# A change to a kernel

A Trainium2 kernel in Tile for eight cores. Each change is traced through the code before it is run; then its result is given, and at the end why.

## The inputs

From the reference program:

~~~python
D_MODEL = 1024
BATCH = 1
SEQ = 2048
DEPTH = 1
GRID_W = 64
CTX_LEN = 256
N_HEADS_A = 8
HEAD_DIM_A = 128
WIDTH_A = N_HEADS_A * HEAD_DIM_A
QKV_CONV = 3
CHUNK = 64
WIDTH_B = 1024
N_GROUPS_B = 8
CONV_B = 3
N_DIR = 2
SPLIT_SIZES = (3 * WIDTH_A, WIDTH_A, 2 * N_DIR * N_HEADS_A, WIDTH_B, WIDTH_B, WIDTH_B, WIDTH_B, D_MODEL, D_MODEL)
IN_COLS = sum(SPLIT_SIZES)
DN_ALPHA = (2.0 * DEPTH) ** 0.25
DN_BETA = (8.0 * DEPTH) ** -0.25
LN_EPS = 1e-5
RMS_EPS = 1e-6
L2_EPS = 1e-6
kernel_name = "hybrid_gdn_shortconv_dit_block"
_first_inputs = setup_float32
~~~

The reference program's inputs, by name, type and shape, before any split over the cores:

~~~text
x: bfloat16 [1, 2048, 1024]
c: bfloat16 [1, 1024]
ctx: bfloat16 [1, 256, 1024]
c_ctx: bfloat16 [1024]
w_mod: bfloat16 [1, 1024, 3072]
b_mod: bfloat16 [1, 3072]
w_in: bfloat16 [1, 1024, 10272]
b_in: bfloat16 [1, 10272]
conv_qkv_w: bfloat16 [1, 3, 3072]
a_log: bfloat16 [1, 2, 8]
dt_bias: bfloat16 [1, 2, 8]
o_norm_w: bfloat16 [1, 128]
conv_b_w: bfloat16 [1, 3, 1024]
conv_b_b: bfloat16 [1, 1024]
w_a: bfloat16 [1, 1024, 1024]
w_b: bfloat16 [1, 1024, 1024]
w_out: bfloat16 [1, 1024, 1024]
ln_g: bfloat16 [1, 1024]
ln_b: bfloat16 [1, 1024]
~~~

## The kernel

This version passes the check below. Parts that the changes do not touch are left out, as marked.

~~~python
import math
import concourse.bass as bass
import concourse.tile as tile
from concourse import mybir
BF = mybir.dt.bfloat16
F32 = mybir.dt.float32
ACTF = mybir.ActivationFunctionType
ALU = mybir.AluOpType
GROUP = [list(range(8))]
LN_EPS = 1e-5
RMS_EPS = 1e-6
L2_EPS = 1e-6
ALPHA = 2.0 ** 0.25
def input_shard_spec():
    return {"w_mod": (None, None, ("core_a", "core_b", "hbm"))}
def kernel(tc, ins, outs):
    nc = tc.nc
    out = outs[0]
    x, c, ctx, c_ctx = ins["x"], ins["c"], ins["ctx"], ins["c_ctx"]
    w_mod, b_mod, w_in, b_in = ins["w_mod"], ins["b_mod"], ins["w_in"], ins["b_in"]
    conv_qkv_w, a_log, dt_bias = ins["conv_qkv_w"], ins["a_log"], ins["dt_bias"]
    o_norm_w, conv_b_w, conv_b_b = ins["o_norm_w"], ins["conv_b_w"], ins["conv_b_b"]
    w_a, w_b, w_out, ln_g, ln_b = ins["w_a"], ins["w_b"], ins["w_out"], ins["ln_g"], ins["ln_b"]
    V, A, P, G, SY = nc.vector, nc.scalar, nc.tensor, nc.gpsimd, nc.sync
# ... lines 25 to 27 left out
    NOSYNC = mybir.DependencyInfo(mybir.DependencyClass.NoSync, mybir.DependencyReason.DATA)
    es = ExitStack()
    with es:
        const = es.enter_context(tc.sbuf_pool(name="const", bufs=1))
        big = es.enter_context(tc.sbuf_pool(name="big", bufs=1))
        wst = es.enter_context(tc.sbuf_pool(name="wst", bufs=4))
        tmp = es.enter_context(tc.sbuf_pool(name="tmp", bufs=2))
        psB = es.enter_context(tc.psum_pool(name="psB", bufs=2))
        psG = es.enter_context(tc.psum_pool(name="psG", bufs=2))
        psR = es.enter_context(tc.psum_pool(name="psR", bufs=2))
# ... lines 38 to 40 left out
        def next_phase(name):
            i = A.preload_act_table_set(name)
            for q in phases[-1]:
                tc.add_manual_dep(i.ins, q.name, NOSYNC, reason="act table order")
            phases.append([i.ins])
        def ph(i):
            tc.add_manual_dep(i.ins, phases[-1][0].name, NOSYNC, reason="act table order")
            phases[-1].append(i.ins)
            return i
        LNEXP, SILU = "natural_log_exp_and_others", "silu_and_others"
        next_phase(LNEXP)
        esM = ExitStack()
        pm = esM.enter_context(tc.sbuf_pool(name="pm", bufs=1, side="right"))
        esA = ExitStack()
        pa = esA.enter_context(tc.sbuf_pool(name="pa", bufs=1))
        prm0 = const.tile([32, 128], BF, name="prm0")
        prm = const.tile([128, 128], BF, name="prm")
        onesb = const.tile([128, 128], BF, name="onesb")
        ident = const.tile([128, 128], BF, name="ident")
# ... lines 60 to 62 left out
        xo = pa.tile([128, 2, 1024], BF, name="xo")
        co = pa.tile([32, 1024], BF, name="co")
        wm = wst.tile([128, 8, 384], BF, name="wm", tag="wB")
        wA = pa.tile([128, 8, 4, 128], BF, name="wA")
        wab32 = const.tile([128, 8, 32], BF, name="wab32")
        al_b = const.tile([128, 2, 8], BF, name="al_b")
        dt_b = const.tile([128, 2, 8], BF, name="dt_b")
        bab_b = const.tile([128, 4, 8], BF, name="bab_b")
        A.dma_start(out=prm0[0:8, :], in_=c[0, :].rearrange("(r f) -> r f", f=128))
        SY.dma_start(out=xo[:, 0], in_=x[0, ds((pid + (pid // 4) * 8) * 128, 128), :])
        A.dma_start(out=prm0[8:16, :], in_=c_ctx[:].rearrange("(r f) -> r f", f=128))
        SY.dma_start(out=co[:], in_=ctx[0, ds(pid * 32, 32), :])
        A.dma_start(out=prm0[16:19, :], in_=b_mod[0, ds(pid * 384, 384)].rearrange("(r f) -> r f", f=128))
        SY.dma_start(out=wm[:], in_=w_mod[0].rearrange("(k p) n -> p k n", p=128))
        SY.dma_start(out=xo[:, 1], in_=x[0, ds((pid + 4) * 128, 128), :])
        G.dma_start(out=prm[33:81, :], in_=b_in[0, 4128:10272].rearrange("(r f) -> r f", f=128))
        G.dma_start(out=prm[19:23, :], in_=b_in[0, 0:4096].rearrange("(s c) -> s c", c=1024)[:, ds(pid * 128, 128)])
        G.dma_start(out=prm[23:32, :], in_=conv_qkv_w[0].rearrange("i (s c) -> (i s) c", c=1024)[:, ds(pid * 128, 128)])
        G.dma_start(out=prm[32:33, :], in_=o_norm_w[:, :])
        G.dma_start(out=prm[81:105, :], in_=conv_b_w[0].rearrange("i (r f) -> (i r) f", f=128))
        G.dma_start(out=prm[105:113, :], in_=conv_b_b[0, :].rearrange("(r f) -> r f", f=128))
        G.dma_start(out=al_b[:], in_=a_log[0].flatten().partition_broadcast(128).rearrange("p (d h) -> p d h", h=8))
        G.dma_start(out=dt_b[:], in_=dt_bias[0].flatten().partition_broadcast(128).rearrange("p (d h) -> p d h", h=8))
        G.dma_start(out=bab_b[:], in_=b_in[0, 4096:4128].partition_broadcast(128).rearrange("p (j h) -> p j h", h=8))
        segw = lambda s: w_in[0, :, 4128 + s * 1024:4128 + (s + 1) * 1024]
        def wload(src, h, after=None):
            w = wst.tile([128, 8, 512], BF, name="wB", tag="wB")
            if after is not None:
                V.tensor_copy(w[0:1, 0, 0:1], after)
            SY.dma_start(out=w[:], in_=src[:, h * 512:h * 512 + 512].rearrange("(k p) n -> p k n", p=128))
            return w
# ... lines 94 to 97 left out
        ones_ms = const.tile([128, 128], BF, name="ones_ms")
        onesf = const.tile([128, 128], F32, name="onesf")
        ut = const.tile([128, 128], F32, name="ut")
        lt = const.tile([128, 128], F32, name="lt")
        sel = const.tile([128, 3, 128], BF, name="sel")
        masks = const.tile([128, 3, 128], BF, name="masks")
        mbd = const.tile([128, 4, 32], BF, name="mbd")
        E16 = const.tile([128, 16, 32], BF, name="E16")
# ... lines 106 to 112 left out
        R6 = const.tile([128, 12, 128], BF, name="R6")
        G.memset(R6[:], 0.0)
        mneg = const.tile([128, 4, 128], BF, name="mneg")
        zb_ = pa.tile([128, 2, 128], BF, name="zb_")
# ... lines 117 to 119 left out
        s8 = pa.tile([128, 16, 8], BF, name="s8")
        s32 = pa.tile([128, 4, 32], BF, name="s32")
        def same(dst, nb, B):
            G.affine_select(dst[:], onesb[:].rearrange("p (b f) -> p b f", f=B), [[-B, nb], [0, B]], ALU.is_ge, 0.0, base=0, channel_multiplier=1)
            G.affine_select(dst[:], dst[:], [[B, nb], [0, B]], ALU.is_ge, 0.0, base=B - 1, channel_multiplier=-1)
# ... lines 125 to 132 left out
        e1 = pa.tile([128, 32], F32, name="e1")
        V.tensor_reduce(e1[:], ident[:].rearrange("p (b f) -> p f b", f=32), mybir.AxisListType.X, ALU.add)
        V.tensor_copy(E16[:], e1[:].unsqueeze(1).to_broadcast([128, 16, 32]))
        epsln = const.tile([128, 4], F32, name="eps")
# ... lines 137 to 140 left out
        def ln_stats(src, np_, nm):
            st = tmp.tile([128, 2, 6], F32, name="st", tag="st")
            for i in range(2):
                V.bn_stats(st[:np_, i, :], src[:, i * 512:(i + 1) * 512])
            mv = tmp.tile([128, 4], F32, name="mv", tag="mv")
            V.bn_aggr(mv[:np_, 0:2], st[:np_])
            ph(A.activation(mv[:np_, 2:3], mv[:np_, 1:2], ACTF.Ln, bias=epsln[:np_, 0:1]))
            ph(A.activation(mv[:np_, 3:4], mv[:np_, 2:3], ACTF.Exp, scale=-0.5))
            return mv
        nTO = pa.tile([128, 8, 160], BF, name="nTO")
        nTM = pa.tile([128, 8, 128], BF, name="nTM")
        nO = pa.tile([128, 8, 8, 160], BF, name="nO")
        nM = pm.tile([128, 8, 8, 128], BF, name="nM")
        n_sb = pa.tile([128, 3, 1024], BF, name="n_sb")
        def normed(i, src, np_, mv):
            V.tensor_scalar(n_sb[:np_, i, :], src, mv[:np_, 0:1], mv[:np_, 3:4], ALU.subtract, ALU.mult)
            pt = psR.tile([128, 8, 128], BF, name="pt", tag="r")
            for k in range(8):
                P.transpose(pt[:, k, :np_], n_sb[:np_, i, k * 128:(k + 1) * 128], ident[:np_, :np_])
            return pt
        def gather(dst, src, stream):
            with tc.collective(replica_groups=GROUP, shared_outs=[dst[:]], sems=1, stream=stream) as cc:
                (recv,) = cc.sems
                inc = cc.remote_dma_broadcast_einops(dst[:], src[:], remote_sem=recv, repeat="R p k t -> S p R k t")
                cc.wait_inc(recv, inc, acquire=[dst[:]])
        ET = mybir.EngineType
        with tc.manual_schedule(engines={ET.DVE, ET.Activation, ET.PE}):
            mvO = ln_stats(xo[:, 0, :], 128, 0)
            pp = psG.tile([128, 128], BF, name="pp", tag="g")
            P.transpose(pp[:, 0:19], prm0[0:19, :], ident[0:19, 0:19])
            pcm = const.tile([128, 32], F32, name="pcm")
            V.tensor_copy(pcm[:, 0:19], pp[:, 0:19])
            sc_e = const.tile([128, 16], F32, name="sc_e")
# ... lines 174 to 177 left out
            scb = const.tile([128, 8, 2], BF, name="scb")
            V.tensor_mul(scb[:].rearrange("p k j -> p j k"), sc_e[:].rearrange("p (j k) -> p j k", j=2),
                         pcm[:, 0:16].rearrange("p (j k) -> p j k", j=2))
            mps = psG.tile([128, 3, 2], F32, name="mps", tag="g")
# ... lines 182 to 184 left out
            modT = const.tile([128, 3, 2], F32, name="modT")
            modi = V.tensor_add(modT[:], mps[:], pcm[:, 16:19].unsqueeze(2).to_broadcast([128, 3, 2]))
            mod = const.tile([128, 8, 3, 2], F32, name="mod")
# ... lines 188 to 203 left out
        pp = psG.tile([128, 128], BF, name="pp", tag="g")
        P.transpose(pp[:], prm[:], ident[:])
        pc = const.tile([128, 128], F32, name="pc")
        V.tensor_copy(pc[:], pp[:])
        pch = const.tile([128, 80], F32, name="pch")
        V.tensor_scalar(pch[:], pc[:, 33:113], 0.5, None, ALU.mult)
        sc1 = const.tile([128, 8, 2], F32, name="sc1")
        V.tensor_scalar(sc1[:], modf[:, 8:16, :], 1.0, None, ALU.add)
        shb = const.tile([128, 8, 2], BF, name="shb")
        V.tensor_copy(shb[:], modf[:, 0:8, :])
        wab = const.tile([128, 8, 4], BF, name="wab")
        late = lambda i: tc.add_manual_dep(i.ins, modi.ins.name, NOSYNC, reason="startup order")
        late(V.tensor_copy(wab[:].unsqueeze(3), wab32[:].rearrange("p k (j h) -> p k j h", h=8)[:, :, :, ds(pid, 1)]))
        sml = const.tile([128, 8], F32, name="sml")
# ... lines 218 to 222 left out
        def colblocks(src, mov, fn, after=None):
            for h in range(2):
                w = src[h] if isinstance(src, list) else wload(src, h, after)
                for j in range(0, 4, 2):
                    ps = psB.tile([128, 2, 256], F32, name="ps", tag="mm")
                    for jj in range(2):
                        for k in range(8):
                            P.matmul(ps[:, jj], w[:, k, (j + jj) * 128:(j + jj + 1) * 128], mov[:, k, :], start=(k == 0), stop=(k == 7))
                    with tc.high_priority():
                        fn(4 * h + j, ps)
        bia = lambda s, j: pc[:, 33 + s * 8 + j:34 + s * 8 + j]
        biah = lambda s, j: pch[:, s * 8 + j:s * 8 + j + 1]
        zsB = big.tile([128, 8, 256], BF, name="zsB", tag="zsB")
        tg = [big.tile([128, 8, 256], BF, name=f"tg{i}") for i in range(2)]
        wX = pm.tile([128, 8, 4, 128], BF, name="wX")
        wC = pa.tile([128, 8, 3, 128], BF, name="wC")
        wabm = const.tile([128, 2, 8, 4], BF, name="wabm")
# ... lines 240 to 245 left out
        bps = psG.tile([128, 4, 2], F32, name="bps", tag="g")
# ... lines 247 to 249 left out
        biasA = const.tile([128, 4, 2], F32, name="biasA")
        V.tensor_add(biasA[:], bps[:], pc[:, 19:23].unsqueeze(2).to_broadcast([128, 4, 2]))
        babp = psG.tile([128, 2, 4], F32, name="babp", tag="g")
# ... lines 253 to 255 left out
        bab = const.tile([128, 2, 4], F32, name="bab")
        V.tensor_add(bab[:], babp[:], sml[:, 4:8].unsqueeze(1).to_broadcast([128, 2, 4]))
        hB = big.tile([128, 8, 256], BF, name="hB", tag="hB")
# ... lines 259 to 261 left out
        nC = pa.tile([128, 8, 8, 32], BF, name="nC")
        nci = V.tensor_copy(nC[:], nO[:, :, :, 0:32].rearrange("p r k t -> p k r t"))
        tc.add_manual_dep(nci.ins, wxi.ins.name, NOSYNC, reason="startup order")
        abp = psS.tile([128, 18, 4], F32, name="abp", tag="s")
# ... lines 266 to 275 left out
        qkv = big.tile([128, 3, 2304], BF, name="qkv")
        zs = big.tile([128, 2048], BF, name="zs")
        cw = lambda s, i: pc[:, 23 + 3 * i + s:24 + 3 * i + s]
        dgw = pm.tile([128, 3, 3, 128], BF, name="dgw")
# ... lines 280 to 282 left out
        ux = [pm.tile([128, 8, 66], BF, name=f"ux{i}") for i in range(6)]
        uc = [pa.tile([128, 258], BF, name=f"uc{i}") for i in range(3)]
        for t in ux + uc:
            G.memset(t[:], 0.0)
        def conv(s, dst, u, n, pool, tag):
            pv = pool.tile([128, 512], F32, name="pv", tag=tag)
            o = pv[:, 0:n] if n == 256 else pv[:].rearrange("p (r t) -> p r t", t=64)
            for i in range(3):
                mv_ = u[:, i:i + n] if n == 256 else u[:, :, i:i + 64]
                P.matmul(o, dgw[:, s, i], mv_, start=(i == 0), stop=(i == 2))
            ph(A.activation(dst, pv[:, 0:n], ACTF.Silu))
        later = []
        def proj_ctx():
            for s in range(3):
                ps = psG.tile([128, 512], F32, name="ps", tag="g")
                for k in range(8):
                    P.matmul(ps[:, 0:256].rearrange("p (r t) -> p r t", t=32), wC[:, k, s, :], nC[:, k], start=(k == 0), stop=(k == 7))
                A.activation(uc[s][:, 1:257], ps[:, 0:256], ACTF.Identity, bias=biasA[:, s, 1:2])
                later.append((qkv[:, s, 0:256], s, uc[s], 256))
        uxn = [0]
        def act_add(o, i_, b_):
            A.activation(o, i_, ACTF.Identity, bias=b_)
        def dve_add(o, i_, b_):
            V.tensor_scalar(o, i_, b_, None, ALU.add)
        def proj(src, sl0, off, ch0, pool, tag, addb, direct=False):
            for s in range(4):
                ps = pool.tile([128, 512], F32, name="ps", tag=tag)
                for k in range(8):
                    P.matmul(ps[:].rearrange("p (r t) -> p r t", t=128), wX[:, k, s, :], src[:, sl0:sl0 + 4, k, off:off + 128],
                             start=(k == 0), stop=(k == 7))
                if s == 3:
                    zv = zs[:, ch0 * 128:ch0 * 128 + 512]
                    if direct:
                        ph(A.activation(zv, ps[:], ACTF.Silu, bias=biasA[:, 3, 0:1]))
                        continue
                    with tc.high_priority():
                        addb(zv, ps[:], biasA[:, 3, 0:1])
                    later.append((zv, None, None, 512))
                    continue
                u = ux[uxn[0] % 6]
                uxn[0] += 1
                with tc.high_priority() if not direct else ExitStack():
                    addb(u[:, :, 1:65], ps[:].rearrange("p (r t) -> p r t", t=64), biasA[:, s, 0:1])
                later.append((qkv[:, s, 256 + ch0 * 128:256 + ch0 * 128 + 512], s, u, 512))
                if direct:
                    convs(True)
        def dve_conv(sg, dst, u):
            t0 = tmp.tile([128, 8, 64], BF, name="t0", tag="sq")
            V.tensor_scalar(t0[:], u[:, :, 0:64], cw(sg, 0), None, ALU.mult)
            t1 = tmp.tile([128, 8, 64], BF, name="t1", tag="rn")
            V.scalar_tensor_tensor(t1[:], u[:, :, 1:65], cw(sg, 1), t0[:], ALU.mult, ALU.add)
            dv = dst.rearrange("p (r t) -> p r t", t=64)
            V.scalar_tensor_tensor(dv, u[:, :, 2:66], cw(sg, 2), t1[:], ALU.mult, ALU.add)
            ph(A.activation(dst, dst, ACTF.Silu))
        def convs(dve=False):
            for dst, sg, u, n in later:
                if dve:
                    dve_conv(sg, dst, u)
                    continue
                if u is None:
                    ph(A.activation(dst, dst, ACTF.Silu))
                else:
                    conv(sg, dst, u, n, psR, "r")
            later.clear()
        proj_ctx()
        lg_in = const.tile([128, 2, 9, 4], F32, name="lg_in")
# ... lines 349 to 357 left out
        def ct(nm, shape=(128, 72), dt=F32):
            return (const if nm == "sp" else pa).tile(list(shape), dt, name=nm)
        ab_, ee, ss, s2, ac, sp = ct("ab_"), ct("ee"), ct("ss"), ct("s2"), ct("ac"), ct("sp")
# ... lines 361 to 373 left out
        gg = const.tile([128, 9, 4], F32, name="gg")
        for d in range(2):
            V.tensor_scalar(gg[:, :, 2 * d:2 * d + 2], spv[:, 0, :, 2 * d:2 * d + 2], sml[:, d:d + 1], -1.0, ALU.mult, ALU.mult)
        gcp = psS.tile([128, 2, 9, 4], F32, name="gcp", tag="s")
# ... lines 378 to 380 left out
        gc = const.tile([128, 2, 36], F32, name="gc")
        V.tensor_copy(gc[:], gcp[:].rearrange("p a b t -> p a (b t)"))
        nbj = const.tile([128, 36], F32, name="nbj")
        spb = sp[:, 36:72]
        V.scalar_tensor_tensor(nbj[:], gc[:, 0], -1.0, spb, ALU.mult, ALU.subtract)
        prt = const.tile([128, 3, 3, 12], BF, name="prt")
        res = const.tile([128, 3, 12], F32, name="res")
# ... lines 388 to 393 left out
        pt = psS.tile([128, 128], BF, name="ptr", tag="s")
        P.transpose(pt[:108, :], prt[:].rearrange("p g a s -> p (g a s)"), ident[:])
        rw = const.tile([108, 128], BF, name="rw")
        V.tensor_copy(rw[:], pt[:108, :])
        for g in range(3):
            SY.dma_start(out=R6[32 * g:32 * g + 3], in_=rw[36 * g:36 * g + 36, :])
        next_phase(SILU)
        convs()
        for sl0, ch0 in ((0, 0), (4, 12)):
            proj(nO, sl0, 32, ch0, psG, "g", act_add, True)
        next_phase(LNEXP)
        esA.close()
        gb = es.enter_context(tc.sbuf_pool(name="gb", bufs=1, reuse_waits="tile"))
        gd = es.enter_context(tc.sbuf_pool(name="gd", bufs=2, reuse_waits="tile"))
        def l2norm(c0, n, pool, tag):
            for s in (1, 0):
                sl = qkv[:, s, c0:c0 + n]
                sq = tmp.tile([128, 512], BF, name="sq", tag="sq")
                V.tensor_mul(sq[:, :n], sl, sl)
                ps = pool.tile([128, 512], F32, name="ps", tag=tag)
                P.matmul(ps[:, :n], onesb[:], sq[:, :n], start=True, stop=True)
                lg = tmp.tile([128, 512], F32, name="lg", tag="lg", bufs=1)
                ph(A.activation(lg[:, :n], ps[:, :n], ACTF.Ln, bias=epsln[:, 1:2]))
                rn = tmp.tile([128, 512], BF, name="rn", tag="rn")
                if s == 0:
                    ph(A.activation(rn[:, :n], lg[:, :n], ACTF.Exp, scale=-0.5, bias=epsln[:, 3:4]))
                else:
                    ph(A.activation(rn[:, :n], lg[:, :n], ACTF.Exp, scale=-0.5))
                V.tensor_mul(sl, sl, rn[:, :n])
        for c0, n in ((0, 256), (256, 512), (256 + 1536, 512)):
            l2norm(c0, n, psG, "g")
        ex = const.tile([128, 3, 36], F32, name="ex")
        V.tensor_sub(ex[:, 1], gc[:, 1], gc[:, 0])
        V.tensor_sub(ex[:, 1], ex[:, 1], sp[:, 36:72])
        ph(A.activation(ex[:, 1], ex[:, 1], ACTF.Exp))
        ph(A.activation(ex[:, 0], gc[:, 0], ACTF.Exp))
        ph(A.activation(ex[:, 2], gc[:, 1], ACTF.Exp))
        GP = gb.tile([128, 18, 2, 128], BF, name="GP")
        QT = qkv[:, 0, :].rearrange("p (c t) -> p c t", t=128)
        KT = qkv[:, 1, :].rearrange("p (c t) -> p c t", t=128)
        VT = qkv[:, 2, :].rearrange("p (c t) -> p c t", t=128)
        Kt, Vt = KT, VT
        def chunkset(c0):
            ps = psR.tile([128, 2, 2, 128], F32, name="psg", tag="r")
            for i in range(2):
                P.matmul(ps[:, i], KT[:, c0 + i, :], qkv[:, 0:2, (c0 + i) * 128:(c0 + i + 1) * 128], start=True, stop=True)
            A.copy(GP[:, c0:c0 + 2], ps[:])
            pt = psR.tile([128, 2, 2, 128], BF, name="pt2", tag="r")
            for i in range(2):
                P.transpose(pt[:, 0, i, :], KT[:, c0 + i, :], ident[:])
                P.transpose(pt[:, 1, i, :], VT[:, c0 + i, :], ident[:])
            A.copy(qkv[:, 1:3, c0 * 128:(c0 + 2) * 128], pt[:].rearrange("p a i t -> p a (i t)"))
        done = set()
        def need(cs):
            for c0 in cs:
                if c0 not in done:
                    done.add(c0)
                    chunkset(c0)
        OTO = gb.tile([128, 8, 128], BF, name="OTO")
        OTM = gb.tile([128, 8, 128], BF, name="OTM")
        def oslot(ch):
            xc = ch - 2
            if 4 <= xc < 12:
                return OTM[:, xc - 4]
            return OTO[:, xc if xc < 4 else xc - 8]
        seen = set()
        Sf = [None, None]
        Sb = [None, None]
        def chunk_of(b, t):
            if b == 0:
                return t % 2
            return 2 * b + t if t < 2 else 18 - 2 * b + (t - 2)
        SBS = [[0, 1, 2], [3, 4, 5, 6], [7, 8]]
        def pidx(nb, bi, t):
            return (t // 2) * 2 * nb + bi * 2 + t % 2
        def cut(ap, stride, off, dstep, count, n):
            return bass.AP(ap.tensor, ap.offset + off, [list(ap.ap[0]), [dstep - off, 2], [stride, count], [1, n]])
        def lowcut(ap, stride, off, dstep, count, n):
            return bass.AP(ap.tensor, ap.offset, [list(ap.ap[0]), [dstep + off, 2], [stride, count], [1, n]])
        def prep(sb):
            D = {}
            q = sb % 2
            gq = g2 if q else gb
            for bi, b in enumerate(SBS[sb]):
                s0 = 4 * b
                cf, cb = chunk_of(b, 0), chunk_of(b, 2)
                need([cf, cb])
                rows = R6[:, 4 * (b % 3):4 * (b % 3) + 4, :]
                ps = psR.tile([128, 4, 128], F32, name="dif", tag="r")
                if b > 0:
                    P.matmul(ps[:], sel[:, b // 3], rows, start=True, stop=True)
                    EG = gd.tile([128, 4, 128], BF, name="EG", tag="EG")
                    ph(A.activation(EG[:], ps[:], ACTF.Exp))
                    ps = psR.tile([128, 4, 128], F32, name="dif", tag="r")
                P.matmul(ps[:], sel[:, b // 3], rows, start=True, stop=False)
                P.matmul(ps[:], ident[:], mneg[:], start=False, stop=True)
                DB = gd.tile([128, 4, 128], BF, name="DB", tag="DB")
                for t in range(4):
                    ph(A.activation(DB[:, t], ps[:, t], ACTF.Exp, bias=nbj[:, s0 + t:s0 + t + 1]))
                NT = gd.tile([128, 4, 128], BF, name="NT", tag="NT")
                PD = gq.tile([128, 4, 128], BF, name="PD", tag=f"PD{bi}{q}")
                QG = gq.tile([128, 4, 128], BF, name="QG", tag=f"QG{bi}{q}")
                hs = [(slice(0, 2), cf), (slice(2, 4), cb)]
                for h, c0 in hs:
                    V.tensor_mul(NT[:, h], GP[:, c0:c0 + 2, 1], DB[:, h])
                nm = gq.tile([128, 3, 4, 128], BF, name="nm", tag=f"nm{bi}{q}")
                V.tensor_mul(nm[:, 0], NT[:], masks[:, 0, :].unsqueeze(1).to_broadcast([128, 4, 128]))
                for m in (1, 2):
                    G.tensor_mul(nm[:, m], NT[:], masks[:, m, :].unsqueeze(1).to_broadcast([128, 4, 128]))
                if b > 0:
                    for h, c0 in hs:
                        V.tensor_mul(PD[:, h], GP[:, c0:c0 + 2, 0], DB[:, h])
                        V.tensor_mul(QG[:, h], QT[:, c0:c0 + 2], EG[:, h])
                D[bi] = (nm, PD, QG, nm[:, 0], nm[:, 1])
            return D
        D = prep(0)
        fill = tc.high_priority(offset=-200000)
        fill.__enter__()
        proj(nM, 0, 0, 4, psB, "mm", dve_add)
        proj(nM, 4, 0, 8, psB, "mm", dve_add)
        xin_ = big.tile([128, 8, 256], BF, name="xin_", tag="e1")
        def f_x(j, ps):
            for jj in range(2):
                act_add(xin_[:, j + jj], ps[:, jj], bia(0, j + jj))
        colblocks(segw(0), hB, f_x, nTM[0:1, 0, 0:1])
        fill.__exit__(None, None, None)
        next_phase(SILU)
        convs()
        next_phase(LNEXP)
        fill = tc.high_priority(offset=-200000)
        fill.__enter__()
        ub = big.tile([128, 8, 4, 66], BF, name="ub", tag="e2")
        G.memset(ub[:], 0.0)
        cz = big.tile([128, 8, 256], BF, name="cz", tag="cz")
        def f_c(j, ps):
            for jj in range(2):
                q = j + jj
                V.scalar_tensor_tensor(ub[:, q, :, 1:65], ps[:, jj].rearrange("p (r t) -> p r t", t=64), bia(2, q),
                                       xin_[:, q].rearrange("p (r t) -> p r t", t=64), ALU.add, ALU.mult)
            p2 = psB.tile([128, 2, 256], F32, name="ps", tag="mm")
            for jj in range(2):
                q = j + jj
                dgb = tmp.tile([128, 3, 128], BF, name="dgb", tag="dgb")
                G.tensor_mul(dgb[:], ident[:].unsqueeze(1).to_broadcast([128, 3, 128]),
                             pc[:, 81 + q:98 + q:8].unsqueeze(2).to_broadcast([128, 3, 128]))
                for i in range(3):
                    P.matmul(p2[:, jj].rearrange("p (r t) -> p r t", t=64), dgb[:, i], ub[:, q, :, i:i + 64], start=(i == 0), stop=(i == 2))
                act_add(cz[:, q], p2[:, jj], pc[:, 105 + q:106 + q])
        colblocks(segw(2), hB, f_c, nTM[0:1, 0, 0:1])
        yb = cz
        def f_b(j, ps):
            for jj in range(2):
                V.scalar_tensor_tensor(yb[:, j + jj], ps[:, jj], bia(1, j + jj), cz[:, j + jj], ALU.add, ALU.mult)
        colblocks(segw(1), hB, f_b)
        fill.__exit__(None, None, None)
        esM.close()
        esQ = ExitStack()
        g2 = esQ.enter_context(tc.sbuf_pool(name="g2", bufs=1, side="right", reuse_waits="tile"))
        def kstage(sb, D):
            for e in range(2):
                for bi, b in enumerate(SBS[sb]):
                    s0 = 4 * b
                    for h, c0 in ((slice(0, 2), chunk_of(b, 0)), (slice(2, 4), chunk_of(b, 2))):
                        G.tensor_mul(D[bi][3 + e][:, h], Kt[:, c0:c0 + 2],
                                     ex[:, e, s0 + h.start:s0 + h.stop].unsqueeze(2).to_broadcast([128, 2, 128]))
        def xstage(sb, D):
            nb = len(SBS[sb])
            ns = 4 * nb
            def packed_mm(m, rhs, lhs=None):
                ps = psP.tile([128, ns, 32], F32, name="pk", tag="pk")
                for bi in range(nb):
                    for t in range(4):
                        i = pidx(nb, bi, t)
                        P.matmul(ps[:, i, :], D[bi][0][:, m, t, :] if lhs is None else lhs[:, i].rearrange("p a b -> p (a b)"),
                                 rhs[:, i, :], start=True, stop=True)
                return ps
            X = gb.tile([128, ns, 32], BF, name="X", tag="X")
            for it in range(7):
                ps = packed_mm(0, X if it else E16[:, 0:ns])
                if it == 0:
                    V.tensor_add(X[:], ps[:], E16[:, 0:ns])
                else:
                    n = 7 - it
                    a_ = [lowcut(z, 8, 8 - n, 64 * nb, 8 * nb, n) for z in (X[:], ps[:], E16[:])]
                    V.tensor_add(a_[0], a_[1], a_[2])
            XT = gb.tile([128, ns, 32], BF, name="XT", tag="XT")
            V.transpose(XT[:], X[:])
            ps = packed_mm(1, X)
            N2 = gb.tile([128, ns, 32], BF, name="N2", tag="N2")
            A.copy(N2[:], ps[:])
            def expand(src, nm):
                o = gb.tile([128, ns, 4, 32], BF, name=nm, tag=nm)
                V.tensor_mul(o[:], src[:].unsqueeze(2).to_broadcast([128, ns, 4, 32]),
                             mbd[:].unsqueeze(1).to_broadcast([128, ns, 4, 32]))
                return o
            N2b = expand(N2, "NXb")
            F = gb.tile([128, ns, 32], BF, name="F", tag="F")
            for it in range(3):
                ps = packed_mm(0, F if it else XT, N2b)
                if it == 0:
                    V.tensor_add(F[:], ps[:], XT[:])
                else:
                    n = 24 - 8 * it
                    a_ = [cut(z, 32, 32 - n, 64 * nb, 2 * nb, n) for z in (F[:], ps[:], XT[:])]
                    V.tensor_add(a_[0], a_[1], a_[2])
            X32 = gb.tile([128, ns, 32], BF, name="X32", tag="X32")
            V.transpose(X32[:], F[:])
            X32b = expand(X32, "NXb")
            Fb = expand(F, "Fb")
            kstage(sb, D)
            return X32b, Fb
        def tstage(sb, D, X32b, Fb):
            bs = SBS[sb]
            nb = len(bs)
            X32v = X32b[:].rearrange("p i a b -> p i (a b)")
            Fbv = Fb[:].rearrange("p i a b -> p i (a b)")
            N3s, T3s, UWs, QEs, ATs = [], [], [], [], []
            for bi in range(nb):
                nm = D[bi][0]
                ps = psG.tile([128, 4, 128], F32, name="n3p", tag="g")
                for t in range(4):
                    P.matmul(ps[:, t], nm[:, 2, t, :], X32v[:, pidx(nb, bi, t), :], start=True, stop=True)
                N3 = gb.tile([128, 4, 128], BF, name="N3", tag=f"N3{bi}")
                A.copy(N3[:], ps[:])
                N3s.append(N3)
                T3s.append(gb.tile([128, 4, 128], BF, name="T3", tag=f"T3{bi}"))
            for it in range(3):
                n = 128 if it == 0 else 128 - 32 * (it + 1)
                o = 128 - n
                for bi in range(nb):
                    N3, T3 = N3s[bi], T3s[bi]
                    fb0 = Fbv[:, 2 * bi, :]
                    fsrc = bass.AP(fb0.tensor, fb0.offset + o, [list(fb0.ap[0]), [2 * nb * 128 - o, 2], [128, 2], [1, n]])
                    ps = psG.tile([128, 4, 128], F32, name="f3p", tag="g")
                    for t in range(4):
                        cs = slice(o, 128) if t < 2 else slice(0, n)
                        P.matmul(ps[:, t, cs], N3[:, t, :], T3[:, t, cs] if it else Fbv[:, pidx(nb, bi, t), :], start=True, stop=True)
                    V.tensor_add(cut(T3[:], 128, o, 256, 2, n), cut(ps[:], 128, o, 256, 2, n), fsrc)
            for bi in range(nb):
                b, T3, KG = bs[bi], T3s[bi], D[bi][3]
                UW = gb.tile([128, 2, 4, 128], BF, name="UW", tag=f"UW{bi}")
                UWs.append(UW)
                psu = psG.tile([128, 4, 128], F32, name="psw", tag="g")
                for t in range(4):
                    P.matmul(psu[:, t], T3[:, t, :], KG[:, t, :], start=True, stop=True)
                A.copy(UW[:, 1], psu[:])
                psu = psG.tile([128, 4, 128], F32, name="psu", tag="g")
                for t in range(4):
                    P.matmul(psu[:, t], T3[:, t, :], Vt[:, chunk_of(b, t), :], start=True, stop=True)
                A.copy(UW[:, 0], psu[:])
            for bi in range(nb):
                b, UW = bs[bi], UWs[bi]
                nm, PD, QG, KG, KD = D[bi]
                AT = gb.tile([128, 4, 128], BF, name="AT", tag=f"T3{bi}")
                QE = gb.tile([128, 4, 128], BF, name="QE", tag=f"N3{bi}")
                psu = psG.tile([128, 4, 128], F32, name="psk", tag="g")
                for t in range(4) if b else (1, 2):
                    P.matmul(psu[:, t], UW[:, 1, t, :], KD[:, t, :], start=True, stop=True)
                ts_ = slice(0, 4) if b else slice(1, 3)
                A.mul(AT[:, ts_], psu[:, ts_], -1.0)
                if b > 0:
                    psu = psG.tile([128, 4, 128], F32, name="psq", tag="g")
                    for t in range(4):
                        P.matmul(psu[:, t], UW[:, 1, t, :], PD[:, t, :], start=True, stop=True)
                    V.tensor_sub(QE[:], QG[:], psu[:])
                for stp in range(2):
                    for d in range(2):
                        scan(b, stp, d, UW, PD, QE, KD, AT)
        SC = psS.tile([128, 2, 2, 128], F32, name="SC", tag="s")
        def scan(b, stp, d, UW, PD, QE, KD, AT):
# ... lines 664 to 679 left out
            first = Sb[d] is None
            P.matmul(pst, KD[:, t, :], UW[:, 0, t, :], start=True, stop=first)
            if not first:
                P.matmul(pst, AT[:, t, :], Sb[d][:], start=False, stop=True)
            nb = gd.tile([128, 128], BF, name="Sb", tag=f"Sb{d}")
            nf = gd.tile([128, 128], F32, name="Sf", tag=f"Sf{d}")
            if first:
                V.tensor_copy(nf[:], pst)
            else:
                V.scalar_tensor_tensor(nf[:], Sf[d][:], ex[:, 2, s0 + t:s0 + t + 1], pst, ALU.mult, ALU.add)
            A.copy(nb[:], nf[:])
            Sb[d], Sf[d] = nb, nf
        mg = big.tile([128, 2, 8, 128], BF, name="mg", tag="e1")
        def tail(pc_i, OT, za, zb):
            OTf = OT[:].rearrange("p c t -> p (c t)")
            for b, z0 in ((0, za), (1, zb)):
                sl = OTf[:, b * 512:b * 512 + 512]
                sq = tmp.tile([128, 512], BF, name="sq", tag="sq")
                ph(A.square(sq[:], sl))
                ps = psR.tile([128, 512], F32, name="ps", tag="r")
                P.matmul(ps[:], ones_ms[:], sq[:], start=True, stop=True)
                lg = tmp.tile([128, 512], F32, name="lg", tag="lg", bufs=1)
                ph(A.activation(lg[:], ps[:], ACTF.Ln, bias=epsln[:, 2:3]))
                rn = tmp.tile([128, 512], BF, name="rn", tag="rn")
                ph(A.activation(rn[:], lg[:], ACTF.Exp, scale=-0.5))
                t1 = tmp.tile([128, 512], BF, name="yt", tag="ma")
                V.scalar_tensor_tensor(t1[:], sl, pc[:, 32:33], rn[:], ALU.mult, ALU.mult)
                V.tensor_mul(sl, t1[:], zs[:, z0 * 128:z0 * 128 + 512])
            yp = ya[:, pc_i]
            with tc.collective(replica_groups=GROUP, shared_outs=[yp], sems=1, stream=f"y{pc_i}") as cc:
                (recv,) = cc.sems
                inc = cc.remote_dma_broadcast_einops(yp, OT[:], remote_sem=recv, rearrange="R p S t -> S p R t")
                cc.wait_inc(recv, inc, acquire=[yp])
            tk = slice(128 * pc_i, 128 * pc_i + 128)
            for h in range(2):
                ps = psB.tile([128, 4, 128], F32, name="ps", tag="mm")
                for j in range(4):
                    for k in range(8):
                        P.matmul(ps[:, j], wa[h][:, k, j * 128:(j + 1) * 128], yp[:, k, :], start=(k == 0), stop=(k == 7))
                hs = slice(4 * h, 4 * h + 4)
                t0 = tmp.tile([128, 4, 128], BF, name="ma", tag="ma")
                V.scalar_tensor_tensor(t0[:], tg[0][:, hs, tk], 1.0, ps[:], ALU.add, ALU.mult)
                V.tensor_add(mg[:, pc_i, hs], t0[:], mb[:, hs, tk])
            r1 = big.tile([128, 1024], F32, name="r1", tag="hB")
            for hf in range(2):
                ps = psB.tile([128, 512], F32, name="ps", tag="mm")
                for k in range(8):
                    P.matmul(ps[:], mg[:, pc_i, k, :], wo[hf][:, k, :], start=(k == 0), stop=(k == 7))
                hs = slice(hf * 512, hf * 512 + 512)
                V.tensor_mul(r1[:, hs], ps[:], gate[:, hs])
                V.scalar_tensor_tensor(r1[:, hs], xr[:, pc_i, hs], ALPHA, r1[:, hs], ALU.mult, ALU.add)
            mv = ln_stats(r1[:], 128, pc_i)
            o = os_[:, pc_i]
            V.tensor_scalar(o, r1[:], mv[:, 0:1], mv[:, 3:4], ALU.subtract, ALU.mult)
            V.tensor_mul(o, o, lngb[:, 0])
            V.tensor_add(o, o, lngb[:, 1])
            if pc_i == 1:
                with tc.collective(replica_groups=GROUP, shared_outs=[oM[:]], sems=1, stream="oM") as cc:
                    (recv,) = cc.sems
                    inc = cc.remote_dma_broadcast_einops(oM[:], o, remote_sem=recv, repeat="R p c -> S p R c")
                    cc.wait_inc(recv, inc, acquire=[oM[:]])
                for g in range(2):
                    SY.dma_start(out=out[0, 512 + 512 * g:1024 + 512 * g, :].rearrange("(r p) c -> p r c", p=128),
                                 in_=oM[:, 4 * g:4 * g + 4])
        def branch_gates():
            def f_z(j, ps):
                for jj in range(2):
                    ph(A.activation(zsB[:, j + jj], ps[:, jj], ACTF.Silu, bias=bia(3, j + jj)))
            colblocks(segw(3), hB, f_z)
            for i in range(2):
                def f_g(j, ps, i=i):
                    for jj in range(2):
                        ph(A.activation(tg[i][:, j + jj], ps[:, jj], ACTF.Tanh, bias=biah(4 + i, j + jj), scale=0.5))
                colblocks(segw(4 + i), hB, f_g)
            V.tensor_mul(yb[:], yb[:], zsB[:])
            mb = big.tile([128, 8, 256], BF, name="mb", tag="e2")
            def f_wb(j, ps):
                V.scalar_tensor_tensor(mb[:, j:j + 2], tg[1][:, j:j + 2], 1.0, ps[:], ALU.add, ALU.mult)
            colblocks(w_b[0], yb, f_wb)
            gate = big.tile([128, 1024], F32, name="gate", tag="cz")
            gh = const.tile([128, 2, 8], BF, name="gh")
            gf = const.tile([128, 8], F32, name="gf")
# ... lines 762 to 764 left out
            for hf in range(2):
                ps = psB.tile([128, 4, 128], F32, name="ps", tag="mm")
                for i in range(2):
                    dg = tmp.tile([128, 4, 128], BF, name="dg", tag="ma")
# ... lines 769 to 772 left out
            lngb = big.tile([128, 2, 1024], BF, name="lngb", tag="zsB")
# ... lines 774 to 776 left out
            wo = [wload(w_out[0], h) for h in range(2)]
            return mb, gate, lngb, wa, wo
        XF = xstage(0, D)
        tstage(0, D, *XF)
        for c0 in (256 + 512, 256 + 1024):
            l2norm(c0, 512, psR, "r")
        D = prep(1)
        XF = xstage(1, D)
        tstage(1, D, *XF)
        esQ.close()
        g3 = es.enter_context(tc.sbuf_pool(name="g3", bufs=1, side="right", reuse_waits="tile"))
        ya = g3.tile([128, 2, 8, 128], BF, name="ya")
        os_ = g3.tile([128, 2, 1024], BF, name="os_")
        oM = g3.tile([128, 8, 1024], BF, name="oM")
        xr = g3.tile([128, 2, 1024], BF, name="xr")
        SY.dma_start(out=xr[:, 0], in_=x[0, ds((pid + (pid // 4) * 8) * 128, 128), :])
        SY.dma_start(out=xr[:, 1], in_=x[0, ds((pid + 4) * 128, 128), :])
        D = prep(2)
        XF = xstage(2, D)
        next_phase(SILU)
        fill = tc.high_priority(offset=-200000)
        fill.__enter__()
        mb, gate, lngb, wa, wo = branch_gates()
        fill.__exit__(None, None, None)
        next_phase(LNEXP)
        with tc.high_priority(offset=-100000):
            tail(1, OTM, 4, 8)
        tstage(2, D, *XF)
        tail(0, OTO, 0, 12)
        oall = [wst.tile([128, 8, 512], BF, name=f"oall{h}", tag="wB") for h in range(2)]
# ... lines 807 to 816 left out
~~~

## The check

Each version is built for the chip and then run in the instruction-level simulator with its race detector on. The run must end, and the outputs must be finite and agree with the reference within bounds. A version can fail by a data race, a semaphore race, a deadlock, NaN or inf, wrong values, a read of memory that it has not written, or a refusal by the build. The simulator fills memory that was never written with NaN and refuses most reads of bytes that still belong to an earlier tile. Tile gives a tile its slot at its first write; tiles of one tag take their slots in the order in which the code first writes them, while other ready work may be reordered; a deadlock over slots is found when the kernel is built.

## Change 1, to the kernel above

~~~diff
--- before.py
+++ after.py
@@ -151,7 +151,7 @@
         nTM = pa.tile([128, 8, 128], BF, name="nTM")
         nO = pa.tile([128, 8, 8, 160], BF, name="nO")
         nM = pm.tile([128, 8, 8, 128], BF, name="nM")
-        n_sb = pa.tile([128, 3, 1024], BF, name="n_sb")
+        n_sb = big.tile([128, 3, 1024], BF, name="n_sb", tag="ns")
         def normed(i, src, np_, mv):
             V.tensor_scalar(n_sb[:np_, i, :], src, mv[:np_, 0:1], mv[:np_, 3:4], ALU.subtract, ALU.mult)
             pt = psR.tile([128, 8, 128], BF, name="pt", tag="r")
@@ -397,14 +397,49 @@
         V.tensor_copy(rw[:], pt[:108, :])
         for g in range(3):
             SY.dma_start(out=R6[32 * g:32 * g + 3], in_=rw[36 * g:36 * g + 36, :])
+        ex = const.tile([128, 3, 36], F32, name="ex")
+        V.tensor_sub(ex[:, 1], gc[:, 1], gc[:, 0])
+        V.tensor_sub(ex[:, 1], ex[:, 1], sp[:, 36:72])
+        ph(A.activation(ex[:, 1], ex[:, 1], ACTF.Exp))
+        ph(A.activation(ex[:, 0], gc[:, 0], ACTF.Exp))
+        ph(A.activation(ex[:, 2], gc[:, 1], ACTF.Exp))
+        SBS = [[0, 1, 2], [3, 4, 5, 6], [7, 8]]
+        def pidx(nb, bi, t):
+            return (t // 2) * 2 * nb + bi * 2 + t % 2
+        def chunk_of(b, t):
+            if b == 0:
+                return t % 2
+            return 2 * b + t if t < 2 else 18 - 2 * b + (t - 2)
+        def dbeg(b, bi, alloc):
+            rows = R6[:, 4 * (b % 3):4 * (b % 3) + 4, :]
+            EG = None
+            if b > 0:
+                ps = psR.tile([128, 4, 128], F32, name="dif", tag="r")
+                P.matmul(ps[:], sel[:, b // 3], rows, start=True, stop=True)
+                EG = alloc("EG", bi)
+                ph(A.activation(EG, ps[:], ACTF.Exp))
+            ps = psR.tile([128, 4, 128], F32, name="dif", tag="r")
+            P.matmul(ps[:], sel[:, b // 3], rows, start=True, stop=False)
+            P.matmul(ps[:], ident[:], mneg[:], start=False, stop=True)
+            DB = alloc("DB", bi)
+            for t in range(4):
+                ph(A.activation(DB[:, t], ps[:, t], ACTF.Exp, bias=nbj[:, 4 * b + t:4 * b + t + 1]))
+            return DB, EG
+        de0 = big.tile([128, 6, 4, 128], BF, name="de0", tag="ns")
+        DE0 = [dbeg(b, bi, lambda nm, bi: de0[:, 2 * bi + (nm == "EG")]) for bi, b in enumerate(SBS[0])]
         next_phase(SILU)
         convs()
         for sl0, ch0 in ((0, 0), (4, 12)):
             proj(nO, sl0, 32, ch0, psG, "g", act_add, True)
+        for sl0, ch0 in ((0, 4), (4, 8)):
+            proj(nM, sl0, 0, ch0, psG, "g", act_add, True)
         next_phase(LNEXP)
         esA.close()
+        esM.close()
         gb = es.enter_context(tc.sbuf_pool(name="gb", bufs=1, reuse_waits="tile"))
         gd = es.enter_context(tc.sbuf_pool(name="gd", bufs=2, reuse_waits="tile"))
+        esQ = ExitStack()
+        g2 = esQ.enter_context(tc.sbuf_pool(name="g2", bufs=1, side="right", reuse_waits="tile"))
         def l2norm(c0, n, pool, tag):
             for s in (1, 0):
                 sl = qkv[:, s, c0:c0 + n]
@@ -422,12 +457,6 @@
                 V.tensor_mul(sl, sl, rn[:, :n])
         for c0, n in ((0, 256), (256, 512), (256 + 1536, 512)):
             l2norm(c0, n, psG, "g")
-        ex = const.tile([128, 3, 36], F32, name="ex")
-        V.tensor_sub(ex[:, 1], gc[:, 1], gc[:, 0])
-        V.tensor_sub(ex[:, 1], ex[:, 1], sp[:, 36:72])
-        ph(A.activation(ex[:, 1], ex[:, 1], ACTF.Exp))
-        ph(A.activation(ex[:, 0], gc[:, 0], ACTF.Exp))
-        ph(A.activation(ex[:, 2], gc[:, 1], ACTF.Exp))
         GP = gb.tile([128, 18, 2, 128], BF, name="GP")
         QT = qkv[:, 0, :].rearrange("p (c t) -> p c t", t=128)
         KT = qkv[:, 1, :].rearrange("p (c t) -> p c t", t=128)
@@ -459,37 +488,20 @@
         seen = set()
         Sf = [None, None]
         Sb = [None, None]
-        def chunk_of(b, t):
-            if b == 0:
-                return t % 2
-            return 2 * b + t if t < 2 else 18 - 2 * b + (t - 2)
-        SBS = [[0, 1, 2], [3, 4, 5, 6], [7, 8]]
-        def pidx(nb, bi, t):
-            return (t // 2) * 2 * nb + bi * 2 + t % 2
         def cut(ap, stride, off, dstep, count, n):
             return bass.AP(ap.tensor, ap.offset + off, [list(ap.ap[0]), [dstep - off, 2], [stride, count], [1, n]])
         def lowcut(ap, stride, off, dstep, count, n):
             return bass.AP(ap.tensor, ap.offset, [list(ap.ap[0]), [dstep + off, 2], [stride, count], [1, n]])
-        def prep(sb):
+        def gdalloc(nm, bi):
+            return gd.tile([128, 4, 128], BF, name=nm, tag=nm)[:]
+        def prep(sb, de):
             D = {}
             q = sb % 2
             gq = g2 if q else gb
             for bi, b in enumerate(SBS[sb]):
-                s0 = 4 * b
                 cf, cb = chunk_of(b, 0), chunk_of(b, 2)
                 need([cf, cb])
-                rows = R6[:, 4 * (b % 3):4 * (b % 3) + 4, :]
-                ps = psR.tile([128, 4, 128], F32, name="dif", tag="r")
-                if b > 0:
-                    P.matmul(ps[:], sel[:, b // 3], rows, start=True, stop=True)
-                    EG = gd.tile([128, 4, 128], BF, name="EG", tag="EG")
-                    ph(A.activation(EG[:], ps[:], ACTF.Exp))
-                    ps = psR.tile([128, 4, 128], F32, name="dif", tag="r")
-                P.matmul(ps[:], sel[:, b // 3], rows, start=True, stop=False)
-                P.matmul(ps[:], ident[:], mneg[:], start=False, stop=True)
-                DB = gd.tile([128, 4, 128], BF, name="DB", tag="DB")
-                for t in range(4):
-                    ph(A.activation(DB[:, t], ps[:, t], ACTF.Exp, bias=nbj[:, s0 + t:s0 + t + 1]))
+                DB, EG = de[bi] if de else dbeg(b, bi, gdalloc)
                 NT = gd.tile([128, 4, 128], BF, name="NT", tag="NT")
                 PD = gq.tile([128, 4, 128], BF, name="PD", tag=f"PD{bi}{q}")
                 QG = gq.tile([128, 4, 128], BF, name="QG", tag=f"QG{bi}{q}")
@@ -503,52 +515,9 @@
                 if b > 0:
                     for h, c0 in hs:
                         V.tensor_mul(PD[:, h], GP[:, c0:c0 + 2, 0], DB[:, h])
-                        V.tensor_mul(QG[:, h], QT[:, c0:c0 + 2], EG[:, h])
+                        (G if sb else V).tensor_mul(QG[:, h], QT[:, c0:c0 + 2], EG[:, h])
                 D[bi] = (nm, PD, QG, nm[:, 0], nm[:, 1])
             return D
-        D = prep(0)
-        fill = tc.high_priority(offset=-200000)
-        fill.__enter__()
-        proj(nM, 0, 0, 4, psB, "mm", dve_add)
-        proj(nM, 4, 0, 8, psB, "mm", dve_add)
-        xin_ = big.tile([128, 8, 256], BF, name="xin_", tag="e1")
-        def f_x(j, ps):
-            for jj in range(2):
-                act_add(xin_[:, j + jj], ps[:, jj], bia(0, j + jj))
-        colblocks(segw(0), hB, f_x, nTM[0:1, 0, 0:1])
-        fill.__exit__(None, None, None)
-        next_phase(SILU)
-        convs()
-        next_phase(LNEXP)
-        fill = tc.high_priority(offset=-200000)
-        fill.__enter__()
-        ub = big.tile([128, 8, 4, 66], BF, name="ub", tag="e2")
-        G.memset(ub[:], 0.0)
-        cz = big.tile([128, 8, 256], BF, name="cz", tag="cz")
-        def f_c(j, ps):
-            for jj in range(2):
-                q = j + jj
-                V.scalar_tensor_tensor(ub[:, q, :, 1:65], ps[:, jj].rearrange("p (r t) -> p r t", t=64), bia(2, q),
-                                       xin_[:, q].rearrange("p (r t) -> p r t", t=64), ALU.add, ALU.mult)
-            p2 = psB.tile([128, 2, 256], F32, name="ps", tag="mm")
-            for jj in range(2):
-                q = j + jj
-                dgb = tmp.tile([128, 3, 128], BF, name="dgb", tag="dgb")
-                G.tensor_mul(dgb[:], ident[:].unsqueeze(1).to_broadcast([128, 3, 128]),
-                             pc[:, 81 + q:98 + q:8].unsqueeze(2).to_broadcast([128, 3, 128]))
-                for i in range(3):
-                    P.matmul(p2[:, jj].rearrange("p (r t) -> p r t", t=64), dgb[:, i], ub[:, q, :, i:i + 64], start=(i == 0), stop=(i == 2))
-                act_add(cz[:, q], p2[:, jj], pc[:, 105 + q:106 + q])
-        colblocks(segw(2), hB, f_c, nTM[0:1, 0, 0:1])
-        yb = cz
-        def f_b(j, ps):
-            for jj in range(2):
-                V.scalar_tensor_tensor(yb[:, j + jj], ps[:, jj], bia(1, j + jj), cz[:, j + jj], ALU.add, ALU.mult)
-        colblocks(segw(1), hB, f_b)
-        fill.__exit__(None, None, None)
-        esM.close()
-        esQ = ExitStack()
-        g2 = esQ.enter_context(tc.sbuf_pool(name="g2", bufs=1, side="right", reuse_waits="tile"))
         def kstage(sb, D):
             for e in range(2):
                 for bi, b in enumerate(SBS[sb]):
@@ -683,11 +652,11 @@
                 P.matmul(pst, AT[:, t, :], Sb[d][:], start=False, stop=True)
             nb = gd.tile([128, 128], BF, name="Sb", tag=f"Sb{d}")
             nf = gd.tile([128, 128], F32, name="Sf", tag=f"Sf{d}")
-            if first:
-                V.tensor_copy(nf[:], pst)
-            else:
-                V.scalar_tensor_tensor(nf[:], Sf[d][:], ex[:, 2, s0 + t:s0 + t + 1], pst, ALU.mult, ALU.add)
-            A.copy(nb[:], nf[:])
+            for dst in (nb, nf):
+                if first:
+                    V.tensor_copy(dst[:], pst)
+                else:
+                    V.scalar_tensor_tensor(dst[:], Sf[d][:], ex[:, 2, s0 + t:s0 + t + 1], pst, ALU.mult, ALU.add)
             Sb[d], Sf[d] = nb, nf
         mg = big.tile([128, 2, 8, 128], BF, name="mg", tag="e1")
         def tail(pc_i, OT, za, zb):
@@ -776,13 +745,45 @@
             wa = [wload(w_a[0], h) for h in range(2)]
             wo = [wload(w_out[0], h) for h in range(2)]
             return mb, gate, lngb, wa, wo
-        XF = xstage(0, D)
-        tstage(0, D, *XF)
+        D0 = prep(0, DE0)
         for c0 in (256 + 512, 256 + 1024):
             l2norm(c0, 512, psR, "r")
-        D = prep(1)
-        XF = xstage(1, D)
-        tstage(1, D, *XF)
+        D1 = prep(1, None)
+        fill = tc.high_priority(offset=-200000)
+        fill.__enter__()
+        xin_ = big.tile([128, 8, 256], BF, name="xin_", tag="e1")
+        def f_x(j, ps):
+            for jj in range(2):
+                act_add(xin_[:, j + jj], ps[:, jj], bia(0, j + jj))
+        colblocks(segw(0), hB, f_x, nTM[0:1, 0, 0:1])
+        ub = big.tile([128, 8, 4, 66], BF, name="ub", tag="e2")
+        G.memset(ub[:], 0.0)
+        cz = big.tile([128, 8, 256], BF, name="cz", tag="cz")
+        def f_c(j, ps):
+            for jj in range(2):
+                q = j + jj
+                V.scalar_tensor_tensor(ub[:, q, :, 1:65], ps[:, jj].rearrange("p (r t) -> p r t", t=64), bia(2, q),
+                                       xin_[:, q].rearrange("p (r t) -> p r t", t=64), ALU.add, ALU.mult)
+            p2 = psB.tile([128, 2, 256], F32, name="ps", tag="mm")
+            for jj in range(2):
+                q = j + jj
+                dgb = tmp.tile([128, 3, 128], BF, name="dgb", tag="dgb")
+                G.tensor_mul(dgb[:], ident[:].unsqueeze(1).to_broadcast([128, 3, 128]),
+                             pc[:, 81 + q:98 + q:8].unsqueeze(2).to_broadcast([128, 3, 128]))
+                for i in range(3):
+                    P.matmul(p2[:, jj].rearrange("p (r t) -> p r t", t=64), dgb[:, i], ub[:, q, :, i:i + 64], start=(i == 0), stop=(i == 2))
+                act_add(cz[:, q], p2[:, jj], pc[:, 105 + q:106 + q])
+        colblocks(segw(2), hB, f_c, nTM[0:1, 0, 0:1])
+        yb = cz
+        def f_b(j, ps):
+            for jj in range(2):
+                V.scalar_tensor_tensor(yb[:, j + jj], ps[:, jj], bia(1, j + jj), cz[:, j + jj], ALU.add, ALU.mult)
+        colblocks(segw(1), hB, f_b)
+        fill.__exit__(None, None, None)
+        XF = xstage(0, D0)
+        tstage(0, D0, *XF)
+        XF = xstage(1, D1)
+        tstage(1, D1, *XF)
         esQ.close()
         g3 = es.enter_context(tc.sbuf_pool(name="g3", bufs=1, side="right", reuse_waits="tile"))
         ya = g3.tile([128, 2, 8, 128], BF, name="ya")
@@ -791,8 +792,8 @@
         xr = g3.tile([128, 2, 1024], BF, name="xr")
         SY.dma_start(out=xr[:, 0], in_=x[0, ds((pid + (pid // 4) * 8) * 128, 128), :])
         SY.dma_start(out=xr[:, 1], in_=x[0, ds((pid + 4) * 128, 128), :])
-        D = prep(2)
-        XF = xstage(2, D)
+        D2 = prep(2, None)
+        XF = xstage(2, D2)
         next_phase(SILU)
         fill = tc.high_priority(offset=-200000)
         fill.__enter__()
@@ -801,7 +802,7 @@
         next_phase(LNEXP)
         with tc.high_priority(offset=-100000):
             tail(1, OTM, 4, 8)
-        tstage(2, D, *XF)
+        tstage(2, D2, *XF)
         tail(0, OTO, 0, 12)
         oall = [wst.tile([128, 8, 512], BF, name=f"oall{h}", tag="wB") for h in range(2)]
         for h in range(2):
~~~

### Trace

1. The hunks, in order.
   - `n_sb` moves from pool `pa` to `big`, tag `ns`.
   - The `ex` block, `SBS`, `pidx` and `chunk_of` move up. A new `dbeg` makes `DB` and `EG`. The new `de0` (tag `ns`) holds them for blocks 0 to 2, before the SILU phase.
   - Both `proj(nM, ...)` calls move into the direct SILU section with `psG`. `esM.close()` and the opening of `g2` move up.
   - `prep(sb, de)` uses `dbeg` or `de0`. For sb > 0 the `QG` product goes to `G`.
   - The x, c and b column blocks move behind `prep(0)` and `prep(1)`. One SILU/LNEXP pair disappears.
   - `scan` computes both `nb` and `nf` on `V` from `pst`.
   - The main sequence becomes D0, l2norm, D1, fill, then the x and t stages.

2. Tag `ns`. `n_sb` is 3·1024·2 = 6144 B and `de0` is 6·4·128·2 = 6144 B, with one slot. Could `de0` be written over live `n_sb` data? The last printed users of `n_sb` are the transposes in `normed`, and none of them needs `de0`. The first `de0` write waits for that release, so there is neither an overwrite nor a cycle. `big` stays open past `esA.close()`, so `de0` survives until `prep(0)`.

3. Indices in `de0`. bi=0, b=0: `DB` is slot 0 and `EG` is None. bi=1: `DB` is slot 2, `EG` slot 3. bi=2: slots 4 and 5. Slot 1 is never written. Is it read? `EG[:, h]` is used only under `if b > 0`, so it is not.

4. Inputs of `dbeg`. `nbj`, `gc` and `sp` are written above it. The `R6` rows come from the three DMAs just before it, and `sel`, `mneg` and `ident` are constants made earlier (some fills are left out). For b=2, `rows` is `R6[:, 8:12]`, inside 12. The bias column `4 * b + t` equals the old `s0 + t`. Each `dif` tile is 2048 B, one bank. Its matmul pair goes start=True/stop=False, then start=False/stop=True on one tile, and the `EG` matmul has its own tile. Two `psR` slots rotate, each freed by an activation. No accumulation group is broken.

5. Activation order. The `ex` and `DE0` exponentials are wrapped in `ph` before `next_phase(SILU)`, thus under LNEXP. The projections and convolutions use Silu inside the SILU phase, and l2norm and preps 0 to 2 follow `next_phase(LNEXP)`. The moved column blocks call only `act_add` (Identity); the Trainium skill (ScalarE) says cheap functions such as identity appear in every set. The wrong-table suspicion closes.

6. Direct projection of `nM`. Slices 0:4 and 4:8 with off 0 fit [128,8,8,128]. The destinations are qkv columns 768:1280 and 1280:1792, and zs columns 512:1024 and 1024:1536, the former ranges. Over four calls `uxn` runs 0 to 11, so each of six `ux` tiles is used twice; call 3 first reuses `ux[0]`, whose readers are the `dve_conv` instructions that tracking orders. Only columns 1:65 are rewritten, so the borders keep their zeros. At s=3 the direct branch applies Silu and continues. `later` is empty at each `convs(True)` exit, so nothing is lost by removing the later `convs()`.

7. Early `esM.close()`. Printed users of `nM`, `wX`, `dgw` and `ux` all precede it: `convs()` uses `dgw`, the four `proj` calls use the rest. `g2` overlays that side and waits for their tiles to be released. The close order on each side stays last-in first-out: `pm` before `g2`, `g2` before `g3`.

8. `nTM` lives in `pa` and is still named after `esA.close()` in two `colblocks` calls. Do `gb` tiles overwrite it first, or wait on it in a circle? A tile's release depends on all its accessors, and `gb` has `reuse_waits="tile"`. An overlapping `PD` or `nm` must therefore wait for the four `V.tensor_copy(w[0:1, 0, 0:1], after)`. Those need `wB` slots. The two segw(0) and two segw(2) tiles fit the four slots once `wm` is released; the segw(0) matmuls behind them need `hB`, `psB` and `act_add` into `xin_`. None of these reads `GP`, `D0`, `D1` or a `gb` tile; `xin_` is the first printed user of tag `e1`. The wait chain ends, even though `prep(0)` stands ahead in the code. The remaining uncertainty is how low-priority copies are picked while `prep(0)` waits, but those copies are ready work that may be reordered.

9. Chunk coverage. `prep(0)` needs chunks 0, 2, 16, 4, 14 (and their pairs); l2norm did columns 0:256, 256:768 and 1792:2304, i.e. chunks 0–5 and 14–17. `prep(1)` needs 6, 8, 10, 12; l2norm at 768 and 1280 covers chunks 6–13 and precedes it. `prep(2)` reuses 14, 4, 16, 2, already in `done`. No chunk is normalised after its transpose overwrote it.

10. D0 and D1 both live. D0 uses `gb` tags ending 0, D1 uses `g2` tags ending 1. Do any collide before use? D2 reuses the `gb` tags, but its code follows `tstage(0, D0, ...)`. `EG`, `DB` and `NT` rotate over two `gd` slots and are consumed within their own block. The names inside `prep` resolve: `s0` is no longer used there, and `g2` is bound before the call.

11. `G.tensor_mul(QG, QT, EG)`: all three are SBUF tiles, so the GPSIMD rule against PSUM is met. `QT` is not rewritten by `chunkset`, which writes only `qkv[:, 1:3]`. Tracking places the semaphores between engines.

12. `scan`. `nb` is now written by `V` from `pst`, then `nf` from the same `pst`. Each `scalar_tensor_tensor` has one PSUM tensor input, `pst`, plus SBUF `Sf[d]`; the Trainium skill (PSUM) allows one per VectorE instruction. Both read the old `Sf[d]`, reassigned only after the loop. The arithmetic is fp32 internally, so `nb` is the same value rounded to bf16. Lines 664–679 are left out and are not judged.

13. Space in bytes per partition. Visible late sum: const about 14400, big 52864 with `ns`, wst 32768, tmp 9920, gb 58368, gd 9216, g3 28672: 206208, against about 208 KiB. The margin is about 6.6 KB before any hidden tiles. The former peak had `pm` (16384+8192+2304+6336 = 33216) beside gb without `ns`: 204608. Growth is 1600 B. Hidden constants could narrow this, but small ones fit.

14. Tags of the moved column blocks: `e1`, `e2` and `cz` in `big` are later taken by `mg`, `mb` and `gate`, in the same code order as before. `yb` and `xin_` are written before use. `branch_gates` is partly left out and its visible use is unchanged.

15. Weighing. No printed line gives a certain fault. The riskiest new access is `de0` carried across `esA.close()` in the slot of `n_sb`; `big.tile(..., tag="ns")` for both closes it. The residual risks are the `nTM` wait chain and the space margin. The forecast is that the run completes with correct values.

Verdict before the run: it passes the check (chance of passing: 82 in 100).

### Result

The version passed the check.

## Why change 1 passed

A near version deadlocked:

~~~text
concourse.bass_interp.DeadlockException: Deadlock detected!
Tile dg_3147 (needed by I-3148, InstTensorTensor from kernel.py::741) is waiting for a slot of tag 'ma' of pool 'tmp' (bufs=2); all of that tag's slots are held by dg_3139, dg_3142.
Tile DB_1206 (needed by I-1207, InstActivation from kernel.py::428) is waiting for a slot of tag 'DB' (without tag= or offset=, a tile's tag is its name) of pool 'gd' (bufs=2); all of that tag's slots are held by DB_1182, DB_1194.
Tile psg_1223 (needed by I-1224, InstMatmult from kernel.py::471) is waiting for a slot of tag 'r' of pool 'psR' (bufs=2); all of that tag's slots are held by dif_1203, dif_1215.
[cut]
~~~

From that version to this one (the hunks that bear on the fault; one other is left out):

~~~diff
--- before.py
+++ after.py
@@ -411,24 +411,21 @@
                 return t % 2
             return 2 * b + t if t < 2 else 18 - 2 * b + (t - 2)
-        def dbeg(sb, alloc):
-            res = []
-            for bi, b in enumerate(SBS[sb]):
-                rows = R6[:, 4 * (b % 3):4 * (b % 3) + 4, :]
-                EG = None
-                if b > 0:
-                    ps = psR.tile([128, 4, 128], F32, name="dif", tag="r")
-                    P.matmul(ps[:], sel[:, b // 3], rows, start=True, stop=True)
-                    EG = alloc("EG", bi)
-                    ph(A.activation(EG, ps[:], ACTF.Exp))
+        def dbeg(b, bi, alloc):
+            rows = R6[:, 4 * (b % 3):4 * (b % 3) + 4, :]
+            EG = None
+            if b > 0:
                 ps = psR.tile([128, 4, 128], F32, name="dif", tag="r")
-                P.matmul(ps[:], sel[:, b // 3], rows, start=True, stop=False)
-                P.matmul(ps[:], ident[:], mneg[:], start=False, stop=True)
-                DB = alloc("DB", bi)
-                for t in range(4):
-                    ph(A.activation(DB[:, t], ps[:, t], ACTF.Exp, bias=nbj[:, 4 * b + t:4 * b + t + 1]))
-                res.append((DB, EG))
-            return res
+                P.matmul(ps[:], sel[:, b // 3], rows, start=True, stop=True)
+                EG = alloc("EG", bi)
+                ph(A.activation(EG, ps[:], ACTF.Exp))
+            ps = psR.tile([128, 4, 128], F32, name="dif", tag="r")
+            P.matmul(ps[:], sel[:, b // 3], rows, start=True, stop=False)
+            P.matmul(ps[:], ident[:], mneg[:], start=False, stop=True)
+            DB = alloc("DB", bi)
+            for t in range(4):
+                ph(A.activation(DB[:, t], ps[:, t], ACTF.Exp, bias=nbj[:, 4 * b + t:4 * b + t + 1]))
+            return DB, EG
         de0 = big.tile([128, 6, 4, 128], BF, name="de0", tag="ns")
-        DE0 = dbeg(0, lambda nm, bi: de0[:, 2 * bi + (nm == "EG")])
+        DE0 = [dbeg(b, bi, lambda nm, bi: de0[:, 2 * bi + (nm == "EG")]) for bi, b in enumerate(SBS[0])]
         next_phase(SILU)
         convs()
@@ -505,5 +502,5 @@
                 cf, cb = chunk_of(b, 0), chunk_of(b, 2)
                 need([cf, cb])
-                DB, EG = de[bi]
+                DB, EG = de[bi] if de else dbeg(b, bi, gdalloc)
                 NT = gd.tile([128, 4, 128], BF, name="NT", tag="NT")
                 PD = gq.tile([128, 4, 128], BF, name="PD", tag=f"PD{bi}{q}")
@@ -752,5 +749,5 @@
         for c0 in (256 + 512, 256 + 1024):
             l2norm(c0, 512, psR, "r")
-        D1 = prep(1, dbeg(1, gdalloc))
+        D1 = prep(1, None)
         fill = tc.high_priority(offset=-200000)
         fill.__enter__()
~~~

The place most likely to break is the two-slot rotation of tag `DB` in pool `gd`. `prep(1, None)` needs four `DB` tiles, for blocks 3 to 6. `DB, EG = de[bi] if de else dbeg(b, bi, gdalloc)` makes each pair after `need([cf, cb])` and before that block's products. When block 5 takes the first slot again, the `psR` tiles on which the readers of block 3's `DB` depend were all first written earlier. For blocks 0 to 2, `de0` holds all pairs in one tile, with no rotation.

The near version ran `dbeg(1, gdalloc)` for all four blocks before `prep`. By the message, `DB_1182` and `DB_1194` hold both slots and `DB_1206` waits. The first slot is freed only by block 3's products, which read `GP`. `GP` needs `psg_1223`, which waits for tag `r`, held by `dif_1203` and `dif_1215`. Counting ids, `dif_1203` feeds I-1207, the instruction that needs `DB_1206`, so the cycle closes. `EG` did not stop first, likely because `QG` reads only `QT` and `EG`, not `GP`. The `ma` line is likely a consequence; the line that makes `dg` is printed, but the instructions that use it are left out.

The deciding rule is the check's: tiles of one tag are first written in code order. It joins `bufs=2` in the code. The build found the deadlock, so nothing reached a chip; the passing version on a chip is not run.

The trace in hindsight. The forecast was right. Step 10 came nearest: "consumed within their own block" is the property that the near version lost, but it was stated without following `DB` through `psg` and `dif`, and step 15 ranked `de0` as the riskiest access instead. Step 11 is false in "which writes only `qkv[:, 1:3]`": `chunkset` also writes `GP[:, c0:c0 + 2]`, the link on which the near version's cycle runs. The byte sums of step 13 recount, including 206208, 204608 and the growth of 1600. The pass settles for the build and simulator the `nTM` wait chain of step 8, which rested on a guess about picking ready work, and the space margin of step 13. Steps 12 and 14 set left-out lines aside.

To carry over. When tile production is hoisted out of a consuming loop, count the tiles first written before the first reader against `bufs`, and follow that reader's inputs through every other tag it shares with the producers, here `r`.
